# A change to a kernel

A Trainium2 kernel in raw Bass. Each change is traced through the code before it is run; then its result is given, and at the end why.

## The inputs

From the reference program:

~~~python
D_MODEL = 1024
BATCH = 1
SEQ = 1024
DEPTH = 2
N_MIXERS = 2
N_ATTN_LAYERS = (DEPTH + 1) // 2
N_POOL_LAYERS = DEPTH // 2
N_HEADS = 8
HEAD_DIM = D_MODEL // (2 * N_HEADS)
V_DIM = 2 * HEAD_DIM
QK_WIDTH = 2 * N_HEADS * HEAD_DIM
ROT_DIM = HEAD_DIM // 4
ROPE_THETA = 500000.0
Q_BLOCK = 128
SUBLN_EPS = 1e-5
POOL_WINDOWS = (2, 4, 8, 16)
N_POOL_GROUPS = len(POOL_WINDOWS)
POOL_GROUP_DIM = D_MODEL // N_POOL_GROUPS
N_GROUPS = 4
EXPERTS_PER_GROUP = 8
N_EXPERTS = N_GROUPS * EXPERTS_PER_GROUP
TOP_K = 2
D_EXPERT = D_MODEL // 2
MOE_BLOCK = 128
ROUTER_BIAS_SCALE = 0.01
DEEPNORM_ALPHA = (2 * DEPTH) ** 0.25
DEEPNORM_BETA = (8 * DEPTH) ** -0.25
LN_EPS = 1e-5
CHUNK = 64
EPS = 1e-6
ROPE_THETA_2 = 10000.0
RET_HEADS = 4
RET_HEAD_DIM = 64
RET_WIDTH = RET_HEADS * RET_HEAD_DIM
MLA_HEADS = 8
MLA_NOPE = 64
MLA_ROPE = 32
MLA_V = 64
MLA_WIDTH = MLA_HEADS * MLA_V
MLA_Q_RANK = 256
MLA_KV_RANK = 128
GLA_HEADS = 4
GLA_DK = 32
GLA_DV = 64
GLA_KWIDTH = GLA_HEADS * GLA_DK
def setup_inputs(seed=0):
    out = dict(first_inputs(seed))
    for name, value in second_inputs(seed + 1).items():
        if name != "x":
            out[name + "_2"] = value
    return out
def setup_inputs(seed=0):
    import zlib
    import numpy as np
    out = dict(_drawn_inputs(seed))
    spreads = {}
    factors = {'attn_lk1': 3.566,
     'attn_lq2': 4.2,
     'attn_sub_g': 4.379,
     'pool_scale': 6.112,
     'moe_b_grp_router': 6.973,
     'moe_b_exp_router': 5.045,
     'norm_w_2': 6.9,
     'ada_b_2': 2.87,
     'mla_q_norm_2': 8.0,
     'w_uq_2': 2.723,
     'mla_kv_norm_2': 8.0,
     'gla_b_g2_2': 8.0,
     'gla_norm_2': 8.0,
     'final_norm_2': 2.874}
    for name, (base, spread) in spreads.items():
        noise = np.random.default_rng([zlib.crc32(name.encode()), seed]).standard_normal(out[name].shape)
        drawn = base * np.exp(spread * noise) if base else spread * noise
        out[name] = jnp.asarray(drawn.astype(out[name].dtype))
    for name, factor in factors.items():
        out[name] = (out[name] * factor).astype(out[name].dtype)
    return out
~~~

## The kernel

This version passes the check below. Parts that the changes do not touch are left out, as marked.

~~~python
import math
from contextlib import ExitStack
import numpy as np
# ... lines 4 to 9 stand in the diff
AX = mybir.AxisListType
P = 128
SEQ = 1024
D = 1024
TILES = SEQ // P
KC = D // P
HALF = 512
HEADS = 8
HD = 64
VD = 2 * HD
QKV = 3 * D
ROT = HD // 4
LAMBDA_INIT = 0.8 - 0.6 * math.exp(0.0)
ALPHA = 4 ** 0.25
LN_EPS = 1e-5
RMS_EPS = 1e-6
NEG = -1.0e30
GROUPS, PER_GROUP = 4, 8
EXPERTS = GROUPS * PER_GROUP
DE = D // 2
OVER = 2 * SEQ // P
BLOCKS = EXPERTS + OVER
BCOLS = BLOCKS + 2
POOL_WINDOWS = (2, 4, 8, 16)
PG = D // len(POOL_WINDOWS)
RH, RD = 4, 64
MH, NOPE, ROPE_D, MV = 8, 64, 32, 64
MQ = NOPE + ROPE_D
MQR, MKVR = 256, 128
GH, GDK, GDV, GRANK = 4, 32, 64, 16
CH = 64
COLS = {}
_at = 0
for _n, _w in (("rq", 256), ("rk", 256), ("rv", 256), ("rz", 256), ("mq", 256), ("mkv", 128), ("mkr", 32),
               ("mz", 512), ("gq", 128), ("gk", 128), ("gv", 256), ("gg", 16), ("gz", 256)):
    COLS[_n] = (_at, _at + _w)
    _at += _w
IN_COLS = _at
NCHUNK = 6
CW = IN_COLS // NCHUNK
def constant_parts():
    p = np.arange(P)[:, None]
    c = np.arange(P)[None, :]
    f = np.float32
    parts = {
        "ident": (p == c).astype(f),
# ... lines 56 to 61 left out
    inv = f(500000.0) ** (-np.arange(0, ROT, 2, dtype=f) / f(ROT))
    ang = np.arange(SEQ, dtype=f)[:, None] * inv[None, :].astype(f)
    for name, t in (("rcos", np.cos(ang)), ("rsin", np.sin(ang))):
        parts[name] = t.astype(f).reshape(TILES, P, ROT // 2).transpose(1, 0, 2).reshape(P, -1)
# ... lines 66 to 80 left out
def inverse_counts():
    t = np.arange(SEQ)
    return np.stack([1.0 / np.minimum(t + 1, w) for w in POOL_WINDOWS]).astype(np.float32).reshape(1, -1)
class Phase:
# ... lines 85 to 90 left out
    def sb(self, name, shape, dt=F32):
        return self.stack.enter_context(self.nc.sbuf_tensor(f"{self.name}_{name}", shape, dt))
    def ps(self, name, shape):
        return self.stack.enter_context(self.nc.psum_tensor(f"{self.name}_{name}", shape, F32))
    def sem(self, name):
        s = self.nc.alloc_semaphore(f"{self.name}_{name}")
        self.sems.append(s)
        return s
    def __exit__(self, *exc):
        self.stack.close()
        if exc[0] is None:
            self.nc.clear_and_free_semaphores(self.sems)
            self.nc.all_engine_barrier()
class Chain:
    def __init__(self, eng, sem, base=0):
        self.eng, self.sem, self.base, self.n = eng, sem, base, 0
    def __call__(self, ins):
        self.n += 1
        ins.then_inc(self.sem, 1)
        return ins
    def wait(self):
        self.eng.wait_ge(self.sem, self.base + self.n)
def rows(ap, i):
    return ap[i * P:(i + 1) * P, :] if isinstance(i, int) else ap[bass.ds(i * P, P), :]
def load_columns(eng, w, src, c, width, ready):
    s = slice(c * width, (c + 1) * width)
    eng.dma_start(w[:, :, s], src[:, s].rearrange("(k p) n -> p k n", p=P)).then_inc(ready, 16)
SETTLED = []
def settle(eng):
    eng.sem_inc(SETTLED[-1], 1)
class Angles:
    def __init__(self, ph, K, positions, tabs):
        self.K, self.positions, self.tabs = K, positions, tabs
# ... lines 124 to 128 left out
        self.p_in, self.own, self.r_ready, self.t_ready = (ph.sem(n) for n in ("p_in", "ang_own", "rest_ready", "tabs_ready"))
    def load(self, nc, sp):
        with nc.allow_non_contiguous_dma(reason="1024 positions"):
            sp.dma_start(self.pi[:, :], self.positions.rearrange("o (t p) -> p (o t)", p=P)).then_inc(self.p_in, 16)
    def reduce(self, dve):
# ... lines 134 to 137 left out
        ch = Chain(dve, self.own)
# ... lines 139 to 145 left out
        step(dve.tensor_tensor(ang[:, :, :], pf[:, :].unsqueeze(2).to_broadcast(shape),
                               self.K["inv"].unsqueeze(1).to_broadcast(shape), ALU.mult))
# ... lines 148 to 163 left out
class Modulation:
    def __init__(self, ph, c, ada_w, ada_b, norm_w, mods):
        assert KC == HEADS
        self.c, self.ada_w, self.ada_b, self.norm_w, self.mods = c, ada_w, ada_b, norm_w, mods
        self.cs, self.ck = ph.sb("c", [P, KC]), ph.sb("ck", [P, 2])
        self.w = ph.sb("ada", [P, 2, 3 * D])
        self.acc = ph.sb("ada_sum", [P, 2, 3 * D])
        self.nw = ph.sb("nw", [P, 2, D])
        self.ones = ph.sb("ones", [P, P])
        self.w_in = [ph.sem(f"ada_in{l}") for l in range(2)]
        self.c_in, self.b_in, self.nw_in, self.cleared, self.c_act, self.taken, self.scaled, self.step, self.m_ready, self.m_done = (
            ph.sem(n) for n in ("c_in", "b_in", "nw_in", "cleared", "c_act", "ada_taken", "ada_scaled", "ada_step", "mod_ready", "mod_done"))
    def load_small(self, nc, sp):
# ... lines 177 to 181 left out
        sp.dma_start(self.acc[0:1, :, :], self.ada_b.rearrange("(o l) n -> o l n", o=1)).then_inc(self.b_in, 16)
    def load(self, sp, h):
        for l in range(2):
            sp.wait_ge(self.step, 2 * h + l + 1)
            settle(sp)
            sp.dma_start(self.w[:, l, :], rows(self.ada_w[l], h)).then_inc(self.w_in[l], 16)
    def silu(self, act):
        act.wait_ge(self.c_in, 16)
        act.activation(self.cs[:, :], self.cs[:, :], ACT.Silu).then_inc(self.c_act, 1)
    def clear(self, pool):
        pool.memset(self.acc[:, :, :], 0.0).then_inc(self.cleared, 1)
        pool.memset(self.ones[:, :], 1.0).then_inc(self.cleared, 1)
        pool.sem_inc(self.step, 2)
        pool.wait_ge(self.b_in, 16)
        pool.wait_ge(self.c_act, 1)
    def add(self, pool, h, l):
        pool.tensor_copy(self.ck[:, l:l + 1], self.cs[:, bass.ds(h, 1)] if not isinstance(h, int) else self.cs[:, h:h + 1]).then_inc(self.taken, 1)
        pool.wait_ge(self.taken, 2 * h + l + 1)
        pool.wait_ge(self.w_in[l], 16 * h + 16)
        pool.wait_ge(self.step, 2 * h + l + 1)
        settle(pool)
        pool.tensor_scalar(self.w[:, l, :], self.w[:, l, :], self.ck[:, l:l + 1], None, ALU.mult).then_inc(self.scaled, 1)
        pool.wait_ge(self.scaled, 2 * h + l + 1)
        pool.tensor_tensor(self.acc[:, l, :], self.acc[:, l, :], self.w[:, l, :], ALU.add).then_inc(self.step, 1)
    def total(self, nc, pe, banks):
        pe.wait_ge(self.step, 2 * HEADS + 2)
        pe.wait_ge(self.cleared, 2)
        for l in range(2):
            for n in range(NCHUNK):
                g = NCHUNK * l + n
                if g >= len(banks):
                    pe.wait_ge(self.m_done, g - len(banks) + 1)
                nc.tensor.matmul(banks[g % len(banks)], self.ones[:, :], self.acc[:, l, n * HALF:(n + 1) * HALF],
                                 start=True, stop=True).then_inc(self.m_ready, 1)
    def put(self, dve, banks):
        dve.wait_ge(self.nw_in, 32)
        for l in range(2):
            for n in range(NCHUNK):
                g = NCHUNK * l + n
                part, s = n // 2, slice(n % 2 * HALF, (n % 2 + 1) * HALF)
                dve.wait_ge(self.m_ready, g + 1)
                src = banks[g % len(banks)]
                if part == 1:
                    dve.scalar_tensor_tensor(self.mods[:, l, 0, s], src, 1.0, self.nw[:, l, s], ALU.add, ALU.mult).then_inc(self.m_done, 1)
# ... lines 226 to 267 stand in the diff
            def _(pool):
# ... lines 269 to 324 stand in the diff
    dq = maps * dk
    U = TILES * maps
    groups = [transpose_banks(i + 1) for i in range(TILES)]
    QK_AT = (2, 3, 4, 5)
    G = len(QK_AT) + sum(groups)
    QK_LAST = sum(groups[:QK_AT[-1] + 1]) + len(QK_AT)
    PSLOTS = 4
    diff = maps == 2
    NORM_AT = 3
    def score_banks(u):
        if u // maps < TILES // 2:
            return [u % 4], u - 4 if u >= 4 else u // 2 - 2
        return [2 * (u % 2), 2 * (u % 2) + 1], u - 2 if u - 2 >= U // 2 else U // 2 - 4 + 2 * (u % 2) + 1
    def each_head(eng, body):
        body(0, 0, 0, first=True, last=False)
        with eng.Fori(0, HEADS // 2 - 1) as p:
            body(2 * p + 1, 1, p, first=False, last=False)
            body(2 * p + 2, 0, p + 1, first=False, last=False)
        body(HEADS - 1, 1, HEADS // 2 - 1, first=False, last=True)
    with Phase(nc, name) as ph:
        qs, ks, vs = ph.sb("q", [P, TILES, dq]), ph.sb("k", [P, TILES, dq]), ph.sb("v", [P, 2, TILES, dv])
        qT, kT = ph.sb("qT", [dq, 2, SEQ]), ph.sb("kT", [dq, 2, SEQ])
        prob = ph.sb("prob", [P, PSLOTS, maps, SEQ])
        aT = ph.sb("aT", [P, TILES, P])
        o_sb = ph.sb("o", [P, 2, TILES, dv])
        mx, bias, total, inv = (ph.sb(n, [P, U]) for n in ("mx", "bias", "total", "inv"))
        s_ps = ph.ps("s", [P, 2 * SEQ])
        tp = ph.ps("tp", [P, 2, 4, P])
        o_ps = ph.ps("o_ps", [P, 2, HALF])
        qk_in, tp_ready, tp_copied, s_ready, exp_done, bias_ready, a_ready, o_ready, o_done, own = (
            ph.sem(n) for n in ("qk_in", "tp_ready", "tp_copied", "s_ready", "exp_done", "bias_ready",
                                "a_ready", "o_ready", "o_done", "own"))
        v_in, stored = ([ph.sem(f"{n}{b}") for b in range(2)] for n in ("v_in", "stored"))
        m = Modulation(ph, *modulation) if modulation else None
        if diff:
            lq = ph.sb("lq", [P, 4, HD])
            lt = ph.sb("lt", [P, 2, HD])
            ls = ph.sb("ls", [P, 4])
            lam = ph.sb("lam", [P, 1])
            gsub = ph.sb("gsub", [P, dv])
            sq = ph.sb("sq", [P, TILES, dv])
            ms, rstd, half = (ph.sb(n, [P, TILES]) for n in ("ms", "rstd", "half"))
            l_in, l_sum, l_exp, ms_ready, norm_own, pool_own, normed = (
                ph.sem(n) for n in ("l_in", "l_sum", "l_exp", "ms_ready", "norm_own", "pool_own", "normed"))
        def scores_of(u):
            first_bank = score_banks(u)[0][0]
            return s_ps[:, first_bank * HALF:first_bank * HALF + (u // maps + 1) * P]
        banks = [s_ps[:, n * HALF:(n + 1) * HALF] for n in range(4)]
        with nc.Block() as block:
            @block.sync
            def _(sp):
# ... lines 376 to 380 left out
                def store(h, b):
                    if diff:
                        sp.wait_ge(normed, h + 1)
                    else:
                        sp.wait_ge(o_done, TILES * h + TILES + 2)
                    settle(sp)
                    sp.dma_start(out(h), o_sb[:, b, :, :]).then_inc(stored[b], 16)
                if diff:
                    for n, part in enumerate(lam_parts):
                        sp.dma_start(lq[:, n, :], part.partition_broadcast(P)).then_inc(l_in, 16)
# ... lines 391 to 394 left out
                if m:
                    m.load_small(nc, sp)
                    m.load(sp, 0)
                sp.wait_ge(tp_ready, 4)
                load_qk(1)
                def turn(h, b):
                    sp.wait_ge(tp_ready, 4 + G * h + QK_LAST)
                    load_qk(h + 2)
                    if m:
                        m.load(sp, h + 1)
                    sp.wait_ge(o_ready, TILES * h + TILES)
                    load_v(h + 2, b)
                    store(h, b)
                with sp.Fori(0, HEADS // 2 - 1) as p:
                    for b in range(2):
                        turn(2 * p + b, b)
                if m:
                    m.load(sp, HEADS - 1)
                store(HEADS - 2, 0)
                store(HEADS - 1, 1)
                for b in range(2):
                    sp.wait_ge(stored[b], 16 * (HEADS // 2 + 1))
            @block.tensor
            def _(pe):
                def transpose_qk(at, parity, n):
                    src = (qs, ks)[n // 2]
                    bank_group(at, parity, [src[:, 4 * (n % 2) + t, :] for t in range(4)])
                def bank_group(at, parity, pieces):
                    pe.wait_ge(tp_copied, at + 1)
                    for n, piece in enumerate(pieces):
                        last = nc.tensor.transpose(tp[0:piece.shape[-1], parity, n, :], piece, K["ident"])
                    last.then_inc(tp_ready, 1)
                def scores(h, b, i):
                    n = (i + 1) * P
                    for mp in range(maps):
# ... lines 430 to 432 left out
                        for c in range(0, n, HALF):
                            w = min(HALF, n - c)
# ... lines 435 to 437 left out
                def head(h, b, turn, first, last):
# ... lines 439 to 480 left out
            def _(act):
                if m:
                    m.silu(act)
                for _ in range(2):
                    act.sem_inc(tp_copied, 1)
                    act.sem_inc(exp_done, 1)
# ... lines 487 to 489 left out
                def copy_group(at, parity, dst, n, rows_):
                    act.wait_ge(tp_ready, at + 1)
                    act.copy(dst, tp[0:rows_, parity, 0:n, :]).then_inc(tp_copied, 1)
                def copy_qk(at, parity, b, n):
                    dst = (qT, kT)[n // 2][:, b, n % 2 * HALF:(n % 2 + 1) * HALF]
# ... lines 495 to 502 left out
                def head(h, b, turn, first, last):
# ... lines 504 to 522 left out
            def _(dve):
                dve.sem_inc(o_done, 2)
                for b in range(2):
                    dve.sem_inc(stored[b], 16)
                ch = Chain(dve, own)
                if diff:
# ... lines 529 to 535 left out
                    ch(dve.tensor_tensor(lam[:, :], ls[:, 2:3], ls[:, 3:4], ALU.subtract))
# ... lines 537 to 550 left out
                def combine(ch, h, i):
# ... lines 552 to 555 left out
                    if diff:
# ... lines 557 to 562 left out
                        dve.scalar_tensor_tensor(p0, p0, inv[:, u:u + 1], p1, ALU.mult, ALU.subtract).then_inc(a_ready, 1)
                def evacuate(ch, h, b, turn, i):
                    dve.wait_ge(o_ready, TILES * h + i + 1)
                    if i == 0:
                        dve.wait_ge(stored[b], 16 * turn + 16)
# ... lines 568 to 573 left out
                def norm(h, b):
                    ch = Chain(dve, norm_own, 2 * h)
# ... lines 576 to 578 left out
                    if not (isinstance(h, int) and h == 0):
# ... lines 580 to 588 left out
                def head(h, b, turn, first, last):
                    ch = Chain(dve, own, per_head * h + before)
                    for i in range(TILES):
# ... lines 592 to 601 left out
                        elif not first:
                            evacuate(ch, h - 1, 1 - b, None, TILES - 1)
                        if diff and i == NORM_AT and not first:
# ... lines 605 to 613 left out
            if diff:
                @block.gpsimd
                def _(pool):
# ... lines 617 to 620 left out
                    def head(h, b, turn, first, last):
# ... lines 622 to 624 left out
                        ch = Chain(pool, pool_own, 2 * h + 1)
# ... lines 626 to 629 left out
                        ch(pool.tensor_tensor(o, o, rstd[:, :].unsqueeze(2).to_broadcast([P, TILES, dv]), ALU.mult))
                        ch.wait()
                        pool.tensor_tensor(o, o, gsub[:, :].unsqueeze(1).to_broadcast([P, TILES, dv]), ALU.mult).then_inc(normed, 1)
                    each_head(pool, head)
def with_constants(nc, stack, consts, body):
# ... lines 635 to 637 left out
    K, at = {}, 0
    for name, a in parts.items():
        K[name] = held[:, at:at + a.shape[1]]
        at += a.shape[1]
    SETTLED.append(nc.alloc_semaphore("settled"))
    with Phase(nc, "load") as ph:
        loaded = ph.sem("loaded")
# ... lines 645 to 649 left out
    body(K)
def diff_attention(nc, K, qkv, lam_parts, sub_g, mix, modulation=None):
    def heads(base, width, ap=None):
        return lambda h: (ap if ap is not None else qkv)[:, bass.ds(h * width + base, width)].rearrange("(t p) c -> p t c", p=P)
# ... lines 654 to 668 left out
def phase_out_norm(nc, K, name, mix, w_out, h_in, g, b, w_gr, b_gr, w_er, b_er, h_out, logits, weights=None):
    NL = GROUPS + EXPERTS
    with Phase(nc, name) as ph:
# ... lines 672 to 675 left out
        xin, res, r, hn = (ph.sb(n, [P, D]) for n in ("x", "res", "r", "hn"))
        xT, hT = ph.sb("xT", [P, KC, P]), ph.sb("hT", [P, KC, P])
        stats, mv = ph.sb("stats", [P, 2, 6]), ph.sb("mv", [P, 2])
        rstd, half = ph.sb("rstd", [P, 1]), ph.sb("half", [P, 1])
        tp = ph.ps("tp", [P, 2, 4, P])
        acc = ph.ps("acc", [P, 2, HALF])
        lg = ph.ps("lg", [P, 1, HALF])
        w_in = [ph.sem(f"w_in{c}") for c in range(2)]
        small_in, x_in, res_in, tp_ready, tp_copied, acc_ready, r_ready = (ph.sem(n) for n in (
            "small_in", "x_in", "res_in", "tp_ready", "tp_copied", "acc_ready", "r_ready"))
        ms_ready, rstd_ready, h_ready, lg_ready, lg_done, stored, own = (ph.sem(n) for n in (
            "ms_ready", "rstd_ready", "h_ready", "lg_ready", "lg_done", "stored", "own"))
        with nc.Block() as block:
            @block.sync
            def _(sp):
                sp.dma_start(xin[:, :], mix[0:P, :]).then_inc(x_in, 16)
# ... lines 692 to 694 left out
                for n, row in enumerate((g, b)):
                    sp.dma_start(gb[:, n, :], row.partition_broadcast(P)).then_inc(small_in, 16)
# ... lines 697 to 700 left out
                def turn(i, transposed):
                    sp.wait_ge(tp_ready, transposed)
                    sp.dma_start(xin[:, :], rows(mix, i + 1)).then_inc(x_in, 16)
                    sp.wait_ge(r_ready, 2 * i + 4)
                    sp.dma_start(res[:, :], rows(h_in, i + 1)).then_inc(res_in, 16)
                    sp.wait_ge(h_ready, i + 1)
                    sp.dma_start(rows(h_out, i), hn[:, :]).then_inc(stored, 16)
# ... lines 708 to 714 left out
                sp.dma_start(rows(h_out, TILES - 1), hn[:, :]).then_inc(stored, 16)
                sp.wait_ge(stored, 16 * (TILES + 1))
            @block.tensor
            def _(pe):
                def transposes(src, n):
                    for bnk in range(2):
                        pe.wait_ge(tp_copied, 2 * n + bnk + 1)
                        for k in range(4):
                            last = nc.tensor.transpose(tp[:, bnk, k, :], src[:, (4 * bnk + k) * P:(4 * bnk + k + 1) * P], K["ident"])
                        last.then_inc(tp_ready, 1)
                def product(i, c):
                    pe.wait_ge(w_in[c], 16)
# ... lines 727 to 730 left out
                    last.then_inc(acc_ready, 1)
# ... lines 732 to 737 left out
                def tile(i, last=False):
# ... lines 739 to 743 left out
                    if not last:
                        pe.wait_ge(x_in, 16 * i + 32)
                        transposes(xin, 2 * i + 1)
                    route(i - 1, 4 * i + 4)
                pe.wait_ge(x_in, 16)
# ... lines 749 to 752 left out
                pe.wait_ge(x_in, 32)
# ... lines 754 to 762 left out
            def _(act):
                act.sem_inc(tp_copied, 1)
                act.sem_inc(tp_copied, 1)
                def copies(dst, n):
                    for bnk in range(2):
                        act.wait_ge(tp_ready, 2 * n + bnk + 1)
                        act.copy(dst[:, 4 * bnk:4 * bnk + 4, :], tp[:, bnk, :, :]).then_inc(tp_copied, 1)
# ... lines 770 to 777 left out
            def _(dve):
                dve.sem_inc(r_ready, 1)
                dve.sem_inc(r_ready, 1)
                dve.sem_inc(lg_done, 1)
                dve.sem_inc(stored, 16)
                def norm(i, ch):
                    dve.wait_ge(res_in, 16 * i + 16)
                    for c in range(2):
                        s = slice(c * HALF, (c + 1) * HALF)
                        dve.wait_ge(acc_ready, 2 * i + c + 1)
                        dve.scalar_tensor_tensor(r[:, s], res[:, s], ALPHA, acc[:, c, :], ALU.mult, ALU.add).then_inc(r_ready, 1)
                    dve.wait_ge(r_ready, 2 * i + 4)
                    layer_norm_steps(dve, ch, r, stats, mv, ms_ready)
                    dve.wait_ge(stored, 16 * i + 16)
                    if not isinstance(i, int):
                        dve.wait_ge(tp_ready, 4 * i + 2)
                    affine(dve, ch, r, mv, gb, rstd, rstd_ready, i, hn, h_ready)
                def put_logits(i):
                    dve.wait_ge(lg_ready, i + 1)
                    dve.tensor_tensor(logits[:, bass.ds(i, 1), :], lg[:, 0:1, 0:NL], br[:, :].unsqueeze(1), ALU.add).then_inc(lg_done, 1)
# ... lines 798 to 810 left out
def phase_route(nc, K, name, logits, gates, dest_i, tok_i, blk_i, pairs_i):
    T = TILES
    NL = GROUPS + EXPERTS
    with Phase(nc, name) as ph:
# ... lines 815 to 824 left out
        cnt, nov, cum, ob, obe, zero = (t2(n, EXPERTS) for n in ("cnt", "nov", "cum", "ob", "obe", "zero"))
# ... lines 826 to 836 left out
        own, m_ready, ranked, exp_in, exp_out, ab_ready, tok_ready = (ph.sem(n) for n in (
            "own", "m_ready", "ranked", "exp_in", "exp_out", "ab_ready", "tok_ready"))
        with nc.Block() as block:
# ... lines 840 to 848 left out
                nc.tensor.matmul(pr[:, :, :], K["before"], M[:, :, :], start=True, stop=False)
# ... lines 850 to 858 left out
            def _(dve):
# ... lines 860 to 884 left out
                dve.tensor_tensor(ge[:, :, :], gl, wide(gmax[:, :], GROUPS), ALU.subtract).then_inc(exp_in, 1)
# ... lines 886 to 898 left out
                dve.tensor_tensor(ex[:, :], v2[:, :], v1[:, :], ALU.subtract).then_inc(exp_in, 1)
# ... lines 900 to 943 left out
                dve.sem_inc(ab_ready, 1)
# ... lines 945 to 961 left out
class ExpertWeights(Phase):
# ... lines 963 to 965 left out
    def __enter__(self):
# ... lines 967 to 969 left out
        self.gu_in, self.d_in = ([self.sem(f"{n}{u}") for u in range(2)] for n in ("gu_in", "d_in"))
        return self
    def load_gate_up(self, sp, e, u):
        for src, dst in zip(self.sources[0], (self.wg, self.wu)):
            sp.dma_start(dst[:, u, :, :], src[bass.ds(e, 1), :, :].rearrange("o (k p) n -> p (o k) n", p=P)).then_inc(self.gu_in[u], 16)
    def load_down(self, sp, e, u):
        sp.dma_start(self.wd[:, u, :, :], self.sources[1][bass.ds(e, 1), :, :].rearrange("o (k p) n -> p (o k) n", p=P)).then_inc(self.d_in[u], 16)
# ... lines 977 to 982 left out
def phase_experts(nc, K, name, h, weights, tok_i, blk_i, pairs_i, y):
    FC = DE // P
    with Phase(nc, name) as ph:
# ... lines 986 to 988 left out
        xT = ph.sb("xT", [P, KC, P])
# ... lines 990 to 992 left out
        tp = ph.ps("tp", [P, 2, 4, P])
# ... lines 994 to 996 left out
        x_in, idx_ready, tp_ready, xT_ready, g_ready, gu_ready, silu_done, h_ready, hp_ready, hT_ready = (
            ph.sem(n) for n in ("x_in", "idx_ready", "tp_ready", "xT_ready", "g_ready", "gu_ready", "silu_done",
                                "h_ready", "hp_ready", "hT_ready"))
        y_ready, y_done = ph.sem("y_ready"), ph.sem("y_done")
        stored = [ph.sem(f"stored{u}") for u in range(2)]
        def pairs(eng):
            return eng.value_load(pairs_i[0:1, 0:1], min_val=EXPERTS // 2, max_val=BLOCKS // 2)
        with nc.Block() as block:
# ... lines 1005 to 1016 left out
            def _(pool):
                n = pairs(pool)
                def gather(b, u):
                    pool.tensor_copy(idx[:, u, :], tok_i[:, bass.ds(b, 1)] if not isinstance(b, int) else tok_i[:, b:b + 1]).then_inc(idx_ready, 1)
                    pool.wait_ge(idx_ready, b + 1)
                    settle(pool)
                    pool.indirect_dma_start(out=xg[:, u, :], out_offset=None, in_=h,
                                            in_offset=bass.IndirectOffsetOnAxis(ap=idx[:, u, :], axis=0)).then_inc(x_in, 16)
                gather(0, 0)
                with pool.Fori(0, n) as p:
                    for u in range(2):
                        b = 2 * p + u
                        pool.wait_ge(tp_ready, 2 * b + 2)
                        gather(b + 1, 1 - u)
                pool.wait_ge(x_in, n * 32 + 16)
                settle(pool)
            @block.tensor
            def _(pe):
                n = pairs(pe)
                def transposes(b, u):
                    pe.wait_ge(x_in, 16 * b + 16)
                    for bnk in range(2):
                        for k in range(4):
                            last = nc.tensor.transpose(tp[:, bnk, k, :], xg[:, u, (4 * bnk + k) * P:(4 * bnk + k + 1) * P], K["ident"])
                        last.then_inc(tp_ready, 1)
                for _ in range(2):
                    pe.sem_inc(gu_ready, 1)
                    pe.sem_inc(y_ready, 2)
                transposes(0, 0)
                with pe.Fori(0, n) as p:
                    for u in range(2):
                        b = 2 * p + u
                        pe.wait_ge(gu_in[u], 32 * p + 32)
                        pe.wait_ge(xT_ready, 2 * b + 2)
# ... lines 1051 to 1060 left out
                            last = nc.tensor.transpose(hp[:, k, :], hh[:, k * P:(k + 1) * P], K["ident"])
# ... lines 1062 to 1071 left out
            def _(act):
                n = pairs(act)
                for u in range(2):
                    act.sem_inc(stored[u], 16)
                def copies(b):
                    for bnk in range(2):
                        act.wait_ge(tp_ready, 2 * b + bnk + 1)
                        act.copy(xT[:, 4 * bnk:4 * bnk + 4, :], tp[:, bnk, :, :]).then_inc(xT_ready, 1)
                copies(0)
                with act.Fori(0, n) as p:
                    for u in range(2):
# ... lines 1083 to 1088 left out
                        act.dma_start(y[bass.ds(b * P, P), :], ysb[:, u, :]).then_inc(stored[u], 16)
                for u in range(2):
                    act.wait_ge(stored[u], n * 16 + 16)
                    settle(act)
            @block.vector
            def _(dve):
                n = pairs(dve)
                dve.sem_inc(h_ready, 1)
                dve.sem_inc(y_done, 2)
                with dve.Fori(0, n) as p:
                    for u in range(2):
# ... lines 1100 to 1105 left out
                        dve.wait_ge(stored[u], 16 * p + 16)
                        for c in range(2):
                            dve.wait_ge(y_ready, 2 * b + c + 5)
                            dve.tensor_copy(ysb[:, u, c * HALF:(c + 1) * HALF], yp[:, c, :]).then_inc(y_done, 1)
def phase_combine(nc, K, name, h, y, gates, dest_i, g, b, out):
    with Phase(nc, name) as ph:
# ... lines 1112 to 1117 left out
        small_in, idx_ready, scaled, used, ms_ready, rstd_ready, h_ready, own = (
            ph.sem(n) for n in ("small_in", "idx_ready", "scaled", "used", "ms_ready", "rstd_ready", "h_ready", "own"))
        h_in, y_in, stored = ([ph.sem(f"{n}{u}") for u in range(2)] for n in ("h_in", "y_in", "stored"))
        PAIRS = TILES // 2
        with nc.Block() as block:
            @block.sync
            def _(sp):
                def load(i, u):
                    sp.dma_start(hin[:, u, :], rows(h, i)).then_inc(h_in[u], 16)
                def store(i, u):
                    sp.wait_ge(h_ready, i + 3)
                    sp.dma_start(rows(out, i), hn[:, u, :]).then_inc(stored[u], 16)
                load(0, 0)
                load(1, 1)
                for n, row in enumerate((g, b)):
                    sp.dma_start(gb[:, n, :], row.partition_broadcast(P)).then_inc(small_in, 16)
# ... lines 1134 to 1141 left out
                for u in range(2):
                    sp.wait_ge(stored[u], 16 * (PAIRS + 1))
            @block.gpsimd
            def _(pool):
                pool.memset(half[:, :], -0.5).then_inc(rstd_ready, 1)
                pool.wait_ge(rstd_ready, 1)
                def gather(i, u):
                    col = slice(i, i + 1) if isinstance(i, int) else bass.ds(i, 1)
                    pool.tensor_copy(idx[:, u, :, :], dest_i[:, :, col]).then_inc(idx_ready, 1)
                    pool.wait_ge(idx_ready, i + 1)
                    settle(pool)
                    for c in range(2):
                        pool.indirect_dma_start(out=yin[:, u, c, :], out_offset=None, in_=y,
                                                in_offset=bass.IndirectOffsetOnAxis(ap=idx[:, u, c, :], axis=0)).then_inc(y_in[u], 16)
# ... lines 1156 to 1177 left out
            def _(dve):
                dve.wait_ge(small_in, 32)
                dve.sem_inc(h_ready, 2)
                for u in range(2):
                    dve.sem_inc(stored[u], 16)
                with dve.Fori(0, PAIRS) as p:
                    for u in range(2):
# ... lines 1185 to 1194 left out
                        dve.wait_ge(stored[u], 16 * p + 16)
                        affine(dve, ch, r[:, u], mv[:, u], gb, rstd[:, u], rstd_ready, i, hn[:, u], h_ready)
def phase_pool(nc, K, h, w_in, w_grp, ls, counts, mix):
# ... lines 1198 to 1200 left out
    with Phase(nc, "pool") as ph:
# ... lines 1202 to 1204 left out
        xin = ph.sb("x", [P, D])
# ... lines 1206 to 1211 left out
        tp = ph.ps("tp", [P, 2, 4, P])
        up = ph.ps("up", [P, 2, HALF])
        yp = ph.ps("yp", [P, 2, HALF])
        w_in_s, small_in, x_in, tp_ready, tp_copied, u_ready, u_copied, p_ready, y_ready, y_done, stored, own, padded = (
            ph.sem(n) for n in ("w_in", "small_in", "x_in", "tp_ready", "tp_copied", "u_ready", "u_copied", "p_ready",
                                "y_ready", "y_done", "stored", "own", "padded"))
        with nc.Block() as block:
            @block.sync
            def _(sp):
                sp.dma_start(xin[:, :], h[0:P, :]).then_inc(x_in, 16)
                for k in range(KC):
                    sp.dma_start(w[:, k, :], w_in[k * P:(k + 1) * P, :]).then_inc(w_in_s, 16)
# ... lines 1224 to 1227 left out
                with sp.Fori(0, TILES - 1) as i:
                    sp.wait_ge(tp_ready, 2 * i + 2)
                    sp.dma_start(xin[:, :], rows(h, i + 1)).then_inc(x_in, 16)
                for g in range(NG):
                    sp.wait_ge(y_done, 2 + TILES // 2 * (g + 1))
                    sp.dma_start(mix[:, g * PG:(g + 1) * PG].rearrange("(t p) c -> p t c", p=P), ysb[:, :, :]).then_inc(stored, 16)
                sp.wait_ge(stored, 16 * NG)
            @block.tensor
            def _(pe):
                with pe.Fori(0, TILES) as i:
                    pe.wait_ge(x_in, 16 * i + 16)
                    for b in range(2):
                        pe.wait_ge(tp_copied, 2 * i + b + 1)
                        for k in range(4):
                            last = nc.tensor.transpose(tp[:, b, k, :], xin[:, (4 * b + k) * P:(4 * b + k + 1) * P], K["ident"])
                        last.then_inc(tp_ready, 1)
                pe.wait_ge(w_in_s, 16 * KC)
# ... lines 1245 to 1272 left out
            def _(act):
                act.sem_inc(tp_copied, 2)
                act.sem_inc(u_copied, 2)
# ... lines 1276 to 1287 left out
            def _(dve):
# ... lines 1289 to 1294 left out
                def window(ct):
                    g = ct // CG
                    dve.wait_ge(u_copied, 2 * ct + 4)
                    src, step, n = u[:, :], 1, 0
                    while step < POOL_WINDOWS[g]:
                        ch(dve.tensor_tensor(s[:, n % 2, PADW:], src[:, PADW:], src[:, PADW - step:PADW + SEQ - step], ALU.add))
                        ch.wait()
                        src, step, n = s[:, n % 2, :], 2 * step, n + 1
# ... lines 1303 to 1323 left out
def phase_project(nc, K, name, x, w_in, q_norm, w_uq, kv_norm, w_ukv, mod, tabs, proj, mq, mk, mkv):
    AB = 3
    with Phase(nc, name) as ph:
# ... lines 1327 to 1329 left out
        xin, h = ph.sb("x", [P, D]), ph.sb("h", [P, D])
        ss, rstd, half = ph.sb("ss", [P, 2]), ph.sb("rstd", [P, 1]), ph.sb("half", [P, 2])
        hT = ph.sb("hT", [P, KC, P])
        row = ph.sb("row", [P, IN_COLS])
        t1 = ph.sb("t1", [P, 4, 8, 32])
# ... lines 1335 to 1339 left out
        tp = ph.ps("tp", [P, 2, 4, P])
        acc = ph.ps("acc", [P, AB, HALF])
# ... lines 1342 to 1350 left out
        col = {n: row[:, a:b] for n, (a, b) in COLS.items()}
        with nc.Block() as block:
            @block.sync
            def _(sp):
# ... lines 1355 to 1361 left out
                def load(i):
# ... lines 1363 to 1414 left out
                def transposes(i):
                    pe.wait_ge(h_ready, i + 1)
                    for b in range(2):
                        pe.wait_ge(tp_copied, 2 * i + b + 1)
                        for k in range(4):
                            last = nc.tensor.transpose(tp[:, b, k, :], h[:, (4 * b + k) * P:(4 * b + k + 1) * P], K["ident"])
                        last.then_inc(tp_ready, 1)
# ... lines 1422 to 1432 left out
                        last = nc.tensor.transpose(lt[:, k, :], lat[:, k * P:(k + 1) * P], K["ident"])
# ... lines 1434 to 1518 left out
            def _(dve):
# ... lines 1520 to 1534 left out
                def first_part(i, base):
# ... lines 1536 to 1538 left out
                    cos, sin = angles(i, 2 * RH, 1)
                    rotate(ch, g[:, :, 0:32], g[:, :, 32:64], g[:, :, 0:32], g[:, :, 32:64], cos, sin, [rt[:, n] for n in range(4)])
                    kr = col["mkr"].unsqueeze(1)
                    cos, sin = angles(i, 1, 2)
# ... lines 1543 to 1562 left out
                def second_part(i, base):
                    ch = Chain(dve, own, base)
                    dve.wait_ge(lp_copied, 4 * i + 6)
                    cos, sin = angles(i, MH, 2)
# ... lines 1567 to 1588 left out
def phase_mix_out(nc, K, name, proj, mla_o, x, w_g2, b_g2, gla_norm, w_out, mod, final_norm, out):
    final = final_norm is not None
    with Phase(nc, name) as ph:
# ... lines 1592 to 1595 left out
        row = ph.sb("row", [P, IN_COLS])
# ... lines 1597 to 1623 left out
        u0, u1, op, acc = (ph.ps(n, [P, HALF]) for n in ("u0", "u1", "op", "acc"))
# ... lines 1625 to 1630 left out
        col = {n: row[:, a:b] for n, (a, b) in COLS.items()}
        scale_g = GDK ** -0.5
        with nc.Block() as block:
            @block.sync
            def _(sp):
# ... lines 1636 to 1642 left out
                def store(i):
                    sp.wait_ge(S["xn_ready"], i + 1)
                    sp.dma_start(rows(out, i), xn[:, :]).then_inc(S["stored"], 16)
# ... lines 1646 to 1827 left out
                act.sem_inc(S["stored"], 16)
# ... lines 1829 to 1960 left out
def program(nc, A, consts, out):
    def scratch(name, *shape):
        return nc.dram_tensor(f"scratch_{name}", shape, F32, kind="Internal").ap()
    qkv, mix, y = scratch("qkv", SEQ, QKV), scratch("mix", SEQ, D), scratch("y", BLOCKS * P, D)
# ... lines 1965 to 1967 left out
    with ExitStack() as stack:
# ... lines 1969 to 1983 left out
        def body(K):
            x = A["x"][0]
            phase_qkv(nc, K, x, A["attn_w_qkv"][0], qkv, y, A["positions_2"], tabs)
            diff_attention(nc, K, qkv, [A[f"attn_{n}"] for n in ("lq1", "lk1", "lq2", "lk2")], A["attn_sub_g"], mix,
                           (A["c_2"], A["ada_w_2"], A["ada_b_2"], A["norm_w_2"], mods))
            moe_layer(K, 0, A["attn_w_o"][0], x, h[0], h[1])
            phase_pool(nc, K, h[1], A["pool_w_in"][0], A["pool_w_grp"][0], A["pool_scale"], A["inverse_counts"], mix)
            moe_layer(K, 1, A["pool_w_out"][0], h[1], h[2], h[3])
            src = h[3]
            for l in range(2):
                r = slice(l, l + 1)
                mod = mods[:, l]
                phase_project(nc, K, f"project{l}", src, A["w_in_2"][l], A["mla_q_norm_2"][r, :], A["w_uq_2"][l],
                              A["mla_kv_norm_2"][r, :], A["w_ukv_2"][l], mod, tabs, proj, mq, mk, mkv)
                mla_attention(nc, K, f"mla{l}", mq, mk, mkv, mla_o)
                phase_mix_out(nc, K, f"mixout{l}", proj, mla_o, src, A["gla_w_g2_2"][l], A["gla_b_g2_2"][r, :],
                              A["gla_norm_2"][r, :], A["w_out_2"][l], mod,
                              A["final_norm_2"].rearrange("(a n) -> a n", a=1) if l == 1 else None, out[0] if l == 1 else x1)
                src = x1
# ... lines 2003 to 2026 left out
~~~

## The check

Each version is built for the chip and then run in the instruction-level simulator with its race detector on. The run must end, and the outputs must be finite and agree with the reference within bounds. A version can fail by a data race, a semaphore race, a deadlock, NaN or inf, wrong values, a read of memory that it has not written, or a refusal by the build. The simulator fills memory that was never written with NaN and refuses most reads of bytes that still belong to an earlier tile.

## Change 1, to the kernel above

~~~diff
--- before.py
+++ after.py
@@ -4,6 +4,7 @@
 import concourse.bass as bass
 from concourse import mybir
 F32 = mybir.dt.float32
+F32R = mybir.dt.float32r
 I32 = mybir.dt.int32
 ALU = mybir.AluOpType
 ACT = mybir.ActivationFunctionType
@@ -226,42 +227,81 @@
                 else:
                     dve.tensor_copy(self.mods[:, l, 1 if part == 0 else 2, s], src).then_inc(self.m_done, 1)
         dve.wait_ge(self.m_done, 2 * NCHUNK)
+def part_hi(act, hi, src):
+    return act.copy(hi, src)
+def part_lo(dve, lo, src, hi):
+    return dve.tensor_tensor(lo, src, hi.bitcast(F32), ALU.subtract)
+def split_product(nc, acc, a, b):
+    n = len(a[0])
+    for k in range(n):
+        nc.tensor.matmul(acc, a[0][k], b[0][k], start=(k == 0), stop=False)
+        nc.tensor.matmul(acc, a[0][k], b[1][k], start=False, stop=False)
+        last = nc.tensor.matmul(acc, a[1][k], b[0][k], start=False, stop=(k == n - 1))
+    return last
 def phase_qkv(nc, K, x, w_qkv, qkv, y=None, positions=None, tabs=None):
+    SLOTS = 4
+    HH = HALF // HD
     with Phase(nc, "qkv") as ph:
-        w = ph.sb("w", [P, KC, QKV])
-        xin = ph.sb("x", [P, D])
-        xT = ph.sb("xT", [P, KC, P])
-        row = ph.sb("row", [P, QKV])
-        t1 = ph.sb("t1", [P, 4, 32, ROT // 2])
+        raw = ph.sb("raw", [P, KC, HALF])
+        wh, wl = ph.sb("wh", [P, 2, KC, HALF], F32R), ph.sb("wl", [P, 2, KC, HALF], F32R)
+        xh, xl = ph.sb("xh", [P, KC, SEQ], F32R), ph.sb("xl", [P, KC, SEQ], F32R)
+        xin = ph.sb("x", [P, 2, D])
+        row = ph.sb("row", [P, SLOTS, HALF])
+        t1 = ph.sb("t1", [P, 4, HH, ROT // 2])
+        zero = ph.sb("zero", [P, D])
         tp = ph.ps("tp", [P, 2, 4, P])
-        acc = ph.ps("acc", [P, NCHUNK, HALF])
-        w_in = [ph.sem(f"w_in{c}") for c in range(NCHUNK)]
-        x_in, tp_ready, xT_ready = (ph.sem(n) for n in ("x_in", "tp_ready", "xT_ready"))
-        acc_ready, row_ready, stored, rope = (ph.sem(n) for n in ("acc_ready", "row_ready", "stored", "rope"))
-        rot_done, zero_set, zeroed = ph.sem("rot_done"), ph.sem("zero_set"), ph.sem("zeroed")
-        zero = ph.sb("zero", [P, D])
+        acc = ph.ps("acc", [P, SLOTS, HALF])
+        raw_in, tp_ready, x_hi, x_lo, w_hi, w_lo, acc_ready, acc_done, rope, row_done, zero_set, zeroed = (
+            ph.sem(n) for n in ("raw_in", "tp_ready", "x_hi", "x_lo", "w_hi", "w_lo", "acc_ready", "acc_done",
+                                "rope", "row_done", "zero_set", "zeroed"))
+        x_in = [ph.sem(f"x_in{u}") for u in range(2)]
+        stored = [ph.sem(f"stored{u}") for u in range(SLOTS)]
         angles = Angles(ph, K, positions, tabs) if tabs is not None else None
+        def each_chunk(eng, body):
+            body(0, 0)
+            with eng.Fori(0, 2) as p:
+                body(2 * p + 1, 1)
+                body(2 * p + 2, 0)
+            body(NCHUNK - 1, 1)
+        def columns(s):
+            return (NCHUNK - 1) * HALF if isinstance(s, int) and s == 0 else (s - 1) * HALF
         with nc.Block() as block:
             @block.sync
             def _(sp):
-                sp.dma_start(xin[:, :], x[0:P, :]).then_inc(x_in, 16)
-                for c in range(NCHUNK):
-                    load_columns(sp, w, w_qkv, c, HALF, w_in[c])
+                def load_raw(s, col):
+                    if s is not None:
+                        sp.wait_ge(w_lo, KC * s + KC)
+                        settle(sp)
+                    sp.dma_start(raw[:, :, :], w_qkv[:, bass.ds(col, HALF)].rearrange("(k p) n -> p k n", p=P)).then_inc(raw_in, 16)
+                def load_x(i):
+                    sp.dma_start(xin[:, i % 2, :], rows(x, i)).then_inc(x_in[i % 2], 16)
+                load_x(0)
+                load_raw(None, columns(0))
+                load_x(1)
                 if angles:
                     angles.load(nc, sp)
+                load_raw(0, columns(1))
+                for i in range(2, TILES):
+                    sp.wait_ge(tp_ready, 2 * (i - 2) + 2)
+                    load_x(i)
                 sp.wait_ge(zero_set, 1)
                 if y is not None:
                     for b in range(EXPERTS, BLOCKS):
                         sp.dma_start(y[b * P:(b + 1) * P, :], zero[:, :]).then_inc(zeroed, 16)
-                def store(i):
-                    sp.wait_ge(rot_done, i + 1)
-                    sp.dma_start(rows(qkv, i), row[:, :]).then_inc(stored, 16)
-                with sp.Fori(0, TILES - 1) as i:
-                    sp.wait_ge(tp_ready, 2 * i + 2)
-                    sp.dma_start(xin[:, :], rows(x, i + 1)).then_inc(x_in, 16)
-                    store(i)
-                store(TILES - 1)
-                sp.wait_ge(stored, 16 * (TILES + 1))
+                def chunk(s, load=True):
+                    for t in range(TILES):
+                        sp.wait_ge(row_done, TILES * s + t + 1)
+                        settle(sp)
+                        sp.dma_start(qkv[t * P:(t + 1) * P, bass.ds(columns(s), HALF)], row[:, t % SLOTS, :]).then_inc(stored[t % SLOTS], 16)
+                    if load:
+                        load_raw(s + 1, columns(s + 2))
+                chunk(0)
+                with sp.Fori(1, NCHUNK - 2) as s:
+                    chunk(s)
+                with sp.Fori(NCHUNK - 2, NCHUNK) as s:
+                    chunk(s, load=False)
+                for u in range(SLOTS):
+                    sp.wait_ge(stored[u], 16 * (NCHUNK * TILES // SLOTS + 1))
                 if y is not None:
                     sp.wait_ge(zeroed, 16 * OVER)
             @block.gpsimd
@@ -269,56 +309,97 @@
                 pool.memset(zero[:, :], 0.0).then_inc(zero_set, 1)
             @block.tensor
             def _(pe):
-                with pe.Fori(0, TILES) as i:
-                    pe.wait_ge(x_in, 16 * i + 16)
+                def transposes(i):
+                    pe.wait_ge(x_in[i % 2], 16 * (i // 2) + 16)
                     for b in range(2):
+                        pe.wait_ge(x_lo, 2 * i + b + 1)
                         for k in range(4):
-                            last = nc.tensor.transpose(tp[:, b, k, :], xin[:, (4 * b + k) * P:(4 * b + k + 1) * P],
-                                                       K["ident"])
+                            last = nc.tensor.transpose(tp[:, b, k, :], xin[:, i % 2, (4 * b + k) * P:(4 * b + k + 1) * P], K["ident"])
                         last.then_inc(tp_ready, 1)
-                    pe.wait_ge(xT_ready, 2 * i + 2)
-                    for c in range(NCHUNK):
-                        pe.wait_ge(w_in[c], 16)
-                        pe.wait_ge(row_ready, NCHUNK * i + c + 1)
-                        for k in range(KC):
-                            last = nc.tensor.matmul(acc[:, c, :], xT[:, k, :], w[:, k, c * HALF:(c + 1) * HALF],
-                                                    start=(k == 0), stop=(k == KC - 1))
-                        last.then_inc(acc_ready, 1)
+                def chunk(s, u):
+                    pe.wait_ge(w_lo, KC * s + KC)
+                    for t in range(TILES):
+                        if isinstance(s, int) and s == 0:
+                            if t + 1 < TILES:
+                                transposes(t + 1)
+                            pe.wait_ge(x_lo, 2 * t + 4)
+                        pe.wait_ge(acc_done, TILES * s + t + 1)
+                        cols = slice(t * P, (t + 1) * P)
+                        split_product(nc, acc[:, t % SLOTS, :], [[p_[:, k, cols] for k in range(KC)] for p_ in (xh, xl)],
+                                      [[p_[:, u, k, :] for k in range(KC)] for p_ in (wh, wl)]).then_inc(acc_ready, 1)
+                transposes(0)
+                each_chunk(pe, chunk)
             @block.scalar
             def _(act):
-                for _ in range(NCHUNK):
-                    act.sem_inc(row_ready, 1)
-                act.sem_inc(stored, 16)
-                with act.Fori(0, TILES) as i:
+                act.sem_inc(acc_done, SLOTS)
+                for u in range(SLOTS):
+                    act.sem_inc(stored[u], 16)
+                def x_his(i):
                     for b in range(2):
                         act.wait_ge(tp_ready, 2 * i + b + 1)
-                        act.copy(xT[:, 4 * b:4 * b + 4, :], tp[:, b, :, :]).then_inc(xT_ready, 1)
-                    for c in range(NCHUNK):
-                        act.wait_ge(acc_ready, NCHUNK * i + c + 1)
-                        if c == 0:
-                            act.wait_ge(stored, 16 * i + 16)
-                        act.copy(row[:, c * HALF:(c + 1) * HALF], acc[:, c, :]).then_inc(row_ready, 1)
+                        part_hi(act, xh[:, 4 * b:4 * b + 4, i * P:(i + 1) * P], tp[:, b, :, :]).then_inc(x_hi, 1)
+                def w_his(s, u, k):
+                    act.wait_ge(raw_in, 16 * s + 16)
+                    part_hi(act, wh[:, u, k, :], raw[:, k, :]).then_inc(w_hi, 1)
+                def chunk(s, u):
+                    first = isinstance(s, int) and s == 0
+                    for t in range(TILES):
+                        if first and t + 1 < TILES:
+                            x_his(t + 1)
+                        act.wait_ge(acc_ready, TILES * s + t + 1)
+                        act.wait_ge(stored[t % SLOTS], 16 * (TILES // SLOTS * s + t // SLOTS) + 16)
+                        act.copy(row[:, t % SLOTS, :], acc[:, t % SLOTS, :]).then_inc(acc_done, 1)
+                        if not (isinstance(s, int) and s == NCHUNK - 1):
+                            w_his(s + 1, 1 - u, t)
+                x_his(0)
+                for k in range(KC):
+                    w_his(0, 0, k)
+                each_chunk(act, chunk)
                 if angles:
                     angles.sines(act)
             @block.vector
             def _(dve):
-                g = row[:, 0:2 * D].rearrange("p (h d) -> p h d", d=HD)
-                r1, r2 = g[:, :, 0:ROT // 2], g[:, :, ROT // 2:ROT]
+                dve.sem_inc(x_lo, 2)
                 if angles:
                     angles.reduce(dve)
-                with dve.Fori(0, TILES) as i:
-                    ch = Chain(dve, rope, 5 * i)
-                    cos = K["rcos"].rearrange("p (t c) -> p t c", t=TILES)[:, bass.ds(i, 1), :].to_broadcast([P, 32, ROT // 2])
-                    sin = K["rsin"].rearrange("p (t c) -> p t c", t=TILES)[:, bass.ds(i, 1), :].to_broadcast([P, 32, ROT // 2])
-                    dve.wait_ge(row_ready, NCHUNK * (i + 1) + 4)
-                    ch(dve.tensor_tensor(t1[:, 0], r1, cos, ALU.mult))
-                    ch(dve.tensor_tensor(t1[:, 1], r2, sin, ALU.mult))
-                    ch(dve.tensor_tensor(t1[:, 2], r1, sin, ALU.mult))
-                    ch(dve.tensor_tensor(t1[:, 3], r2, cos, ALU.mult))
-                    ch.wait()
-                    ch(dve.tensor_tensor(r1, t1[:, 0], t1[:, 1], ALU.subtract))
-                    dve.wait_ge(row_ready, NCHUNK * (i + 2))
-                    dve.tensor_tensor(r2, t1[:, 2], t1[:, 3], ALU.add).then_inc(rot_done, 1)
+                def x_los(i):
+                    for b in range(2):
+                        dve.wait_ge(x_hi, 2 * i + b + 1)
+                        part = (slice(None), slice(4 * b, 4 * b + 4), slice(i * P, (i + 1) * P))
+                        part_lo(dve, xl[part], tp[:, b, :, :], xh[part]).then_inc(x_lo, 1)
+                def w_los(s, u, k):
+                    dve.wait_ge(w_hi, KC * s + k + 1)
+                    part_lo(dve, wl[:, u, k, :], raw[:, k, :], wh[:, u, k, :]).then_inc(w_lo, 1)
+                def chunk(s, u):
+                    rotated = not (isinstance(s, int) and s in (0, NCHUNK - 1))
+                    for t in range(TILES):
+                        if isinstance(s, int) and s == 0 and t + 1 < TILES:
+                            x_los(t + 1)
+                        dve.wait_ge(acc_done, TILES * s + t + 1 + SLOTS)
+                        if rotated:
+                            ch = Chain(dve, rope, 5 * (TILES * (s - 1) + t))
+                            g = row[:, t % SLOTS, :].rearrange("p (h d) -> p h d", d=HD)
+                            r1, r2 = g[:, :, 0:ROT // 2], g[:, :, ROT // 2:ROT]
+                            cos, sin = (K[n].rearrange("p (t c) -> p t c", t=TILES)[:, t:t + 1, :].to_broadcast([P, HH, ROT // 2])
+                                        for n in ("rcos", "rsin"))
+                            if t:
+                                ch.wait()
+                            ch(dve.tensor_tensor(t1[:, 0], r1, cos, ALU.mult))
+                            ch(dve.tensor_tensor(t1[:, 1], r2, sin, ALU.mult))
+                            ch(dve.tensor_tensor(t1[:, 2], r1, sin, ALU.mult))
+                            ch(dve.tensor_tensor(t1[:, 3], r2, cos, ALU.mult))
+                            ch.wait()
+                            ch(dve.tensor_tensor(r1, t1[:, 0], t1[:, 1], ALU.subtract))
+                            dve.tensor_tensor(r2, t1[:, 2], t1[:, 3], ALU.add).then_inc(row_done, 1)
+                            dve.wait_ge(row_done, TILES * s + t + 1)
+                        else:
+                            dve.sem_inc(row_done, 1)
+                        if not (isinstance(s, int) and s == NCHUNK - 1):
+                            w_los(s + 1, 1 - u, t)
+                x_los(0)
+                for k in range(KC):
+                    w_los(0, 0, k)
+                each_chunk(dve, chunk)
 def transpose_banks(n):
     return (n + 3) // 4
 def phase_attention(nc, K, name, q, k, v, out, maps, dk, dv, mask, scale, lam_parts=None, sub_g=None, modulation=None):
~~~

### Trace

1. Hunks in order.
   - Header: adds `F32R`.
   - New helpers: `part_hi` (ACT copy), `part_lo` (DVE subtract, hi read through `bitcast(F32)`), `split_product` (three matmuls per k).
   - `phase_qkv` buffers: `raw`, `wh`/`wl` (2 slots), `xh`/`xl`, two-slot `xin`, four-slot `row`, smaller `t1`. PSUM: `tp` 2 banks, `acc` 4. Twelve single semaphores, plus `x_in[2]` and `stored[4]`.
   - `each_chunk`, `columns`: chunks become the outer loop, the last V chunk first.
   - sync: `load_raw`, `load_x`, stores per tile and chunk.
   - tensor, scalar, vector: rewritten around `chunk(s, u)`.

2. Header and helpers. ACT copies to SBUF F32R from PSUM (`tp`) or SBUF (`raw`). DVE subtracts with one PSUM input at most (`tp[:, b]` against `xh` in SBUF), inside the PSUM page's limit of one PSUM tensor input. The DMA page says a float32r destination always casts, for DMA; for an engine write the Trainium skill does not say. If the copy rounds, hi+lo holds nearly all of fp32 and only lo·lo is dropped. Both operands of every matmul are F32R, and both were written through F32R tiles. For k=0 the first matmul has `start=True`, and the last (k=7, lo·hi) has `stop=True`: one group of 24 per bank, never interleaved with another in that bank. No illegal operand appears.

3. Space. `raw` 16 KiB, `wh`+`wl` 64, `xh`+`xl` 64, `xin` 8, `row` 8, `t1` 1, `zero` 4: 165 KiB, against 124 before (96+4+4+12+4+4). Usable is about 208. Program-level tiles (lines 1969-1983), the constants and the Angles tiles are left out; the mods implied by `mods[:, l, 0, s]` take 24 KiB. That gives 189 plus unseen small tables, so the total cannot be formed. It is a real but unproven risk. PSUM is 6 banks of 8.

4. Column map. `columns(0)` = 2560; s=1..5 give 0, 512, 1024, 1536, 2048. All six are covered once. `rotated` is false for s=0 (V) and s=5 (2048, V), true for s=1..4 (q and k, columns 0..2047). `each_chunk` calls s=0; 1,2; 3,4; 5 with u=0,1,0,1,0,1. SP runs 0, Fori 1..3, Fori 4..5. A 512-wide chunk holds HH=8 heads of 64, and the rope tables sliced at `t:t+1` broadcast to [P,8,8], which matches `t1[:, 0]`. Indices agree.

5. Does `raw` get overwritten early? `load_raw(None)` makes raw_in 16. `load_raw(0, columns(1))` waits w_lo ≥ 8, so all eight `w_los(0,0,k)` are done, and each followed its `w_hi`. Chunk 0 then issues `load_raw(1, columns(2))` at w_lo ≥ 16, and s=3 issues `load_raw(4, columns(5))` at w_lo ≥ 40. Six loads give 96. The last reader, `w_his(5, 1, t)`, waits 16·5+16 = 96. Loads never overlap, so the shared counter is unambiguous.

6. Weight slots. In chunk s=1 (u=1), ACT writes `wh[:, 0]` for s=2 after acc_ready ≥ 9+t. Matmuls complete in program order, so chunk 0's readers of slot 0 are done. DVE's `wl[:, 0]` write follows w_hi ≥ 17+t. PE's chunk 2 needs w_lo ≥ 24, which is the eighth `w_los(2)`. Ordered both ways.

7. X path and `tp`. PE transposes tile i, bank b, at x_lo ≥ 2i+b+1; with the initial 2, i=1, b=0 needs 3, meaning `x_los(0)` on bank 0 has finished, and that followed ACT's read through `x_hi`. So ACT and DVE never share a bank, and PE comes after both. The matmul for t waits 2t+4, which is tile t's lo in both halves. For t=7 that is 18, the full count. `xin`: load_x(7) waits tp_ready 12, so tile 5 is out of slot 1; x_in[1] for tile 7 waits 64, four loads. Each slot's loads are serialized by that wait.

8. Can the startup deadlock? DVE first runs `angles.reduce`, whose input is loaded by `angles.load`, which SP issues before it waits on w_lo. Its hidden body cannot need ACT's `sines`: those come after ACT's loop, here as before. Then `x_los(0)` needs x_hi, from tile 0's transposes and the initial x_lo=2; `w_los(0)` needs raw_in 16. w_lo=8 frees SP and PE.
   The tight place is ACT at t=4, waiting stored[0] ≥ 32 while SP may still be in the load_x loop. load_x(7) needs tile 5 transposed, which PE does at t=4 before its matmul, needing x_lo 12 (tile 4's lo, DVE at t=3) and x_in[1] 48 (load_x(5), issued at tp_ready 8). None of these needs a store. SP then passes `zero_set`, queues the y zeros and stores tile 0. Progress holds.
   Next boundary: ACT at s=1, t=0 needs raw_in 48. SP issues that load after row_done 8 and w_lo 16, both reached by DVE at s=0, t=7, with no wait on chunk 1. It closes, and so do later chunks by the same counts.

9. `acc` and `row`. PE's n-th tile waits acc_done ≥ n+1 with 4 pre-added: tile 4 needs 5, the first copy. ACT's row write at s=0, t=4 waits stored[0] 32 (one store); s=1, t=0 waits 48 (two); s=5, t=7 waits 16·(10+1)+16 = 192, eleven stores. SP's final wait is 16·13, twelve stores plus the initial. DVE touches the row after acc_done ≥ 8s+t+5, meaning that copy has landed.

10. Rope chain. Base 5(8(s−1)+t): five increments per tile, 8 tiles per chunk; s=2, t=0 gives 40. At t=0 no `ch.wait()` stands: is `t1` then rewritten while the previous r1 subtract still reads it? The preceding tile ended with `dve.wait_ge(row_done, ...)`, met by the r2 add issued after that subtract. The PSUM page calls VectorE's queue strict FIFO, so the subtract finished earlier. The same argument makes r1 final when SP's store sees row_done. Within a tile, `ch.wait()` separates the four products from their use.

11. `row_done` mixes `dve.sem_inc` (s=0, s=5) and instruction increments (s=1..4). Could a sequencer increment pass an earlier one? Each rotated tile waits for its own count before going on, so at s=5 all 40 have landed. At s=0 the increment follows the acc_done wait and DVE has written nothing to the row. Each count means one tile.

12. Weighing. Every traced count closes; no order, value or first-write fault was found. Remaining risks are the SBUF total in step 3 and an unseen rule on F32R operands. The riskiest new access is ACT overwriting `wh` slot 0 during chunk 1, closed by `act.wait_ge(acc_ready, TILES * s + t + 1)`. The forecast is a pass, with a refused build as the alternative.

Verdict before the run: it passes the check (chance of passing: 79 in 100).

### Result

The version passed the check.

## Why change 1 passed

A near version deadlocked:

~~~text
DeadlockException: Deadlock detected!
simulate(): machine quiescent with 25 timeline(s) still parked — deadlock:
  core 0 I-119: parked on SemWait { wait: SyncWait { sync_type: semaphore, id: 106, ant_name: Some("qkv_w_lo"), wait_mode: sem_ge_imm, wait_value: Some(16), wait_reg: None }, receive_overhead_ns: 0 }
  core 0 I-1302: parked on SemWait { wait: SyncWait { sync_type: semaphore, id: 115, ant_name: Some("qkv_stored0"), wait_mode: sem_ge_imm, wait_value: Some(32), wait_reg: None }, receive_overhead_ns: 8 }
[cut]
~~~

From that version to this one:

~~~diff
--- before.py
+++ after.py
@@ -240,5 +240,4 @@
     return last
 def phase_qkv(nc, K, x, w_qkv, qkv, y=None, positions=None, tabs=None):
-    ORDER = [4, 0, 1, 2, 3, 5]
     SLOTS = 4
     HH = HALF // HD
@@ -266,5 +265,5 @@
             body(NCHUNK - 1, 1)
         def columns(s):
-            return ORDER[s] * HALF if isinstance(s, int) else (s - 1) * HALF
+            return (NCHUNK - 1) * HALF if isinstance(s, int) and s == 0 else (s - 1) * HALF
         with nc.Block() as block:
             @block.sync
@@ -290,14 +289,16 @@
                     for b in range(EXPERTS, BLOCKS):
                         sp.dma_start(y[b * P:(b + 1) * P, :], zero[:, :]).then_inc(zeroed, 16)
-                def chunk(s, u, load=True):
-                    if load:
-                        load_raw(s + 1, columns(s + 2))
+                def chunk(s, load=True):
                     for t in range(TILES):
                         sp.wait_ge(row_done, TILES * s + t + 1)
                         settle(sp)
                         sp.dma_start(qkv[t * P:(t + 1) * P, bass.ds(columns(s), HALF)], row[:, t % SLOTS, :]).then_inc(stored[t % SLOTS], 16)
-                with_load = NCHUNK - 2
-                for s in range(NCHUNK):
-                    chunk(s, s % 2, load=s < with_load)
+                    if load:
+                        load_raw(s + 1, columns(s + 2))
+                chunk(0)
+                with sp.Fori(1, NCHUNK - 2) as s:
+                    chunk(s)
+                with sp.Fori(NCHUNK - 2, NCHUNK) as s:
+                    chunk(s, load=False)
                 for u in range(SLOTS):
                     sp.wait_ge(stored[u], 16 * (NCHUNK * TILES // SLOTS + 1))
~~~

The place most easily broken is the order of SP's work inside `chunk`. `load_raw(s + 1, columns(s + 2))` waits for `w_lo` ≥ 8·(s+1)+8, which is 16 in chunk 0. Those 16 need `w_los(1, 1, 7)`, done at t=7 of chunk 0 after ACT's `w_his` for that k. At t=4 ACT already stops at `act.wait_ge(stored[t % SLOTS], ...)` for 32: the preset 16 plus the store of tile 0. The row has four slots, so SP must store early tiles before `w_lo` can reach 16.

The near version put `load_raw` before the store loop. Its message shows the cycle: one instruction parked on `qkv_w_lo` ≥ 16 and one on `qkv_stored0` ≥ 32. Their engines are not printed; the values fit SP's load and ACT's copy.

Here the stores come first. SP passes each `row_done` in turn, ACT gets its slots, and the load then waits on work that needs no further store: DVE reaches `w_lo` 16 at s=0, t=7. The same holds for every later chunk that loads. The deciding rule comes from the code: SP meets its waits in program order, and the two versions differ in that order. The message confirms the cycle. Chip behaviour was not run.

The trace in hindsight. Step 8 decided it: it found ACT waiting `stored[0] ≥ 32` at t=4, and found that the next load follows "row_done 8 and w_lo 16, both reached by DVE at s=0, t=7". Steps 5 and 9 supply the matching counts, and all three recount correctly. One phrase is wrong: step 5 calls `w_his(5, 1, t)` the last reader of `raw`, but `w_los(5, 1, t)` reads `raw` after it; that read is ordered through `w_hi`, so the count of 96 stands. Step 3 could not total the space because lines are left out, and step 8 assumed the hidden body of `angles.reduce` is harmless. Step 2 left open whether an engine write to F32R rounds, and step 12 left open an unseen rule on F32R operands. The pass settles for the checker that the build has space, that those operands are taken, and that the hidden angle code does not block.

To carry over. When one queue both refills an input buffer and stores results from a few slots, check that the refill's wait can be met without any store standing behind it on that queue; count how many slots the producers need first.
